# A change to a kernel

A Trainium2 kernel in raw Bass. Each change is traced through the code before it is run; then its result is given, and at the end why.

## The inputs

From the reference program:

~~~python
D_MODEL = 2048
BATCH = 1
SEQ = 256
DEPTH = 1
N_MIXERS = 2
N_HEADS = 16
HEAD_DIM = 128
N_KV_GROUPS = 4
HEADS_PER_GROUP = N_HEADS // N_KV_GROUPS
CMP_BLOCK = 32
CMP_STRIDE = 16
CMP_HIDDEN = 2 * HEAD_DIM
SEL_BLOCK = 64
SEL_TOPK = 16
WINDOW = 512
Q_BLOCK = 128
N_GATES = 3
KV_WIDTH = N_KV_GROUPS * HEAD_DIM
NSA_IN_COLS = N_HEADS * HEAD_DIM + 6 * KV_WIDTH + N_GATES * N_HEADS
REL_BUCKETS = 32
REL_MAX_DIST = 128
SSM_GROUP = 16
SSM_GROUPS = D_MODEL // SSM_GROUP
SSM_STATE = 64
D_FF = ((8 * D_MODEL + 2) // 3 + 255) // 256 * 256
N_NSA_LAYERS = (DEPTH + N_MIXERS - 1) // N_MIXERS
N_S5_LAYERS = DEPTH // N_MIXERS
RMS_EPS = 1e-6
NEG_INF = -1e30
FORCE_SCORE = 1e9
MIX_WIDTH = D_MODEL
BLOCK = 128
EPS = 1e-6
SWA_HEADS = 16
SWA_KV_HEADS = 2
SWA_HEAD_DIM = 64
SWA_GROUP = SWA_HEADS // SWA_KV_HEADS
WINDOW_2 = 128
MLA_HEADS = 8
MLA_Q_RANK = 384
MLA_KV_RANK = 128
MLA_NOPE_DIM = 128
MLA_ROPE_DIM = 64
MLA_V_DIM = 128
MLA_QK_DIM = MLA_NOPE_DIM + MLA_ROPE_DIM
def setup_inputs(seed=0):
    out = dict(first_inputs(seed))
    for name, value in second_inputs(seed + 1).items():
        if name != "x":
            out[name + "_2"] = value
    return out
def setup_inputs(seed=0):
    import zlib
    import numpy as np
    out = dict(_drawn_inputs(seed))
    spreads = {}
    factors = {'mix_norm_g': 7.388,
     'ffn_norm_g': 4.024,
     'final_norm_g': 2.806,
     'cmp_pos_k': 8.0,
     'b_mod_2': 3.729,
     'attn_norm_g_2': 8.0,
     'swa_sinks_2': 45.867,
     'rel_bias_2': 3.033,
     'mla_q_norm_g_2': 8.0,
     'mla_kv_norm_g_2': 8.0,
     'mlp_norm_g_2': 6.159,
     'final_norm_g_2': 7.775}
    for name, (base, spread) in spreads.items():
        noise = np.random.default_rng([zlib.crc32(name.encode()), seed]).standard_normal(out[name].shape)
        drawn = base * np.exp(spread * noise) if base else spread * noise
        out[name] = __import__('jax').numpy.asarray(drawn.astype(out[name].dtype))
    for name, factor in factors.items():
        out[name] = (out[name] * factor).astype(out[name].dtype)
    return out
~~~

## The kernel

This version passes the check below. Parts that the changes do not touch are left out, as marked.

~~~python
import math
from collections import deque
import numpy as np
import concourse.bass as bass
from concourse import mybir
F32 = mybir.dt.float32
F32R = mybir.dt.float32r
ALU = mybir.AluOpType
ACT = mybir.ActivationFunctionType
AX_X = mybir.AxisListType.X
S = 256
D = 2048
KT = D // 128
FF1 = 5632
FF2 = 8192
NEG = -1e30
EPS = 1e-6
NRAW = 4
KB = 1024
BASE = 16 * KB + 128
IN_NAMES = [
    "x", "rel_bias", "mix_norm_g", "ffn_norm_g", "final_norm_g", "nsa_w_in", "nsa_w_out",
# ... lines 23 to 32 left out
    def onehot(dist, far):
        t = np.zeros((33, len(dist)), np.float32)
        for i, d in enumerate(dist):
            if 0 <= d < far:
                t[bucket[d], i] = 1.0
            else:
                t[32, i] = 1.0
        return t
# ... lines 41 to 54 left out
WIDE = [("w", 0, 0, 0, 2 * S), ("w", 128, 1, 0, 2 * S)]
TOK512 = [("t0", 0, 0, 0, 512), ("t1", 0, 1, 0, 512)]
CMP = [("c", 0, 0, 0, 256)]
class Plan:
    def __init__(self):
        self.slabs, self.chunks, self.parts, self.order = [], [], [], []
        self.loads = []
        self.bank_turn = {}
        self.bank_count = {b: 0 for b in range(4, 8)}
    def slab(self, kind, arg, w, row0, kts, c0, ncol, groups, x, per=None, base=0):
        per = per or max(1, min(8, 2048 // ncol))
        s = dict(tail={("down1z", 12): 1, ("out2", 12): 1, ("down2z", 12): 2}.get((kind, arg), 0), i=len(self.slabs), kind=kind, arg=arg, w=w, row0=row0, kts=kts, c0=c0, nc=ncol,
                 groups=groups, x=x, base=base, reg=len(self.slabs) % 2)
        s["list"] = [(s, k, min(per, kts - k), k + per >= kts) for k in range(0, kts, per)]
        self.slabs.append(s)
        return s
    def queue(self, *together):
        for i in range(max(len(s["list"]) for s in together)):
            for s in together:
                if i < len(s["list"]):
                    n = len(self.chunks)
                    _, _, nk, last = s["list"][i]
                    self.chunks.append(s["list"][i])
                    h = (nk + 1) // 2
                    for a, z in ((0, h), (h, nk)):
                        if z > a:
                            self.parts.append((n, a, z))
                    s["end"] = len(self.parts)
    def mix(self, some, others):
        pairs = zip([c for s in some for c in s["list"]], [c for s in others for c in s["list"]])
        for pair in pairs:
            for c in pair:
                n = len(self.chunks)
                self.chunks.append(c)
                h = c[2] // 2
                self.parts += [(n, 0, h), (n, h, c[2])]
    def uses(self, unit, *banks):
        for b in banks:
            self.bank_turn[unit, b] = self.bank_count[b]
            self.bank_count[b] += 1
    def put(self, *unit):
        self.order.append(unit)
BANKS_OF = {"toep": (5, 7), "gates": (5,), "kcc": (4,), "vcc": (5,), "cscore": (6,), "cturn": (6,), "cmpturn": (4,),
            "scores": (4, 5), "turn": (6,), "values": (7,), "modt": (7,), "vrows": (5,), "xturn": (4, 5), "rowcast": (6,)}
def make_plan():
    P = Plan()
    slab, queue, put = P.slab, P.queue, P.put
# ... lines 102 to 120 left out
    def down(kind, w, row0, kts, x, pair=False):
        new = [slab(kind, 4 * i, w, row0, kts, 512 * i, 512, TOK512, x) for i in range(4)]
        if pair:
            queue(new[0], new[1])
        else:
            queue(new[0])
            queue(new[1])
        queue(new[2])
        queue(new[3])
        return new
# ... lines 131 to 148 left out
    W = "w_in_2"
    sl_qa = [slab("qa", i, W, 0, KT, 256 * i, 256, WIDE, "h4", per=4) for i in range(2)]
    sl_ka = slab("ka", 0, W, 0, KT, 1024, 256, [("f", 0, 0, 0, S), ("f", 128, 0, 256, S)], "h4")
    sl_qa += [slab("qa", i, W, 0, KT, 256 * i, 256, WIDE, "h4") for i in range(2, 4)]
    sl_cq = slab("cq", 0, W, 0, KT, 1280, 384, [("f", 0, 0, 0, S), ("f", 128, 0, 256, S), ("f", 256, 1, 0, S)], "h4", per=4)
    sl_ckv = slab("ckv", 0, W, 0, KT, 1664, 192, [("f", 0, 0, 0, S), ("f", 64, 0, 256, S)], "h4")
    queue(sl_qa[0], sl_qa[1])
    for s in (sl_ka, sl_qa[2], sl_qa[3], sl_cq, sl_ckv):
# ... lines 157 to 169 left out
    for pi, (s0, n) in enumerate(((0, 12), (12, 10), (22, 10))):
        up = [slab("relu", j, "w_ff1_2", 0, KT, 256 * (s0 + j), 256, WIDE, "h6", per=4 if s0 + j < 2 else None)
              for j in range(n)]
        for j, s in enumerate(up):
# ... lines 174 to 198 left out
            s["x0"] = xt
            xt += 2
            s["free"] = ("x", xt)
        else:
            count[s["reg"]] += 1
            s["free"] = (s["reg"], count[s["reg"]])
    side, later, every = deque(), [], []
    st = dict(split=0, cursor=0, rate=1, due=0.0, parts=0, held=[], owed=0, gemv=0.0, credit=0.0, acc_busy=False)
    have = {"h1": 0, "h2": 0, "h3": 0, "h5": 0, "row": 0, "rstd": False}
    unscaled = []
    normed = {"h4": 0, "h6": 0}
    flushing = []
    gemvs = deque()
    for p in range(6):
        gemvs.extend([(p, k) for k in range(16)] + [None, None])
    def unit(*u):
        P.uses(u, *BANKS_OF.get(u[0], ()))
        if u[0] == "ssq":
            if u[1] == 0:
                P.uses(("sum", 0), 6)
        elif u[0] == "latent":
            P.uses(("sum", 3 + u[1]), 6)
        put(*u)
        if u[0] == "xturn" and u[1] == "h3":
            have["h3"] = u[2] + 4
        if u[0] == "rowcast":
            have["row"] = u[1]
        if u == ("rstd", 0):
            have["rstd"] = True
            while unscaled:
                put("feat", unscaled.pop(0))
    def load(what, i):
        P.loads.append((what, i))
        put("load", len(P.loads) - 1)
        return len(P.loads) - 1
    def split():
        if st["split"] < len(P.parts):
            u = st["split"]
            n, a, _ = P.parts[u]
            if a == 0:
                load("w", n)
            put("split", u)
            st["split"] += 1
    def step():
        u = side.popleft()
        if u is None:
            return
        if callable(u):
            u()
        else:
            unit(*u)
    def flush_later():
        todo = later[:]
        later.clear()
        for u in todo:
            unit(*u)
    def tick():
        st["due"] += st["rate"]
        while st["due"] >= 1:
            st["due"] -= 1
            if side:
                step()
    def drain():
        while side:
            step()
    def next_gemv():
        if not gemvs:
            return
        g = gemvs.popleft()
        if g is None:
            return
        while st["acc_busy"]:
            step()
        load("g", g)
        put("gemv", *g)
        if g[1] == 15:
            st["acc_busy"] = True
            for q in range(4):
                side.extend([None] * (5 if q == 0 else 2) + [lambda q=q, p=g[0]: modt(p, q)])
    def modt(p, q):
        unit("modt", p, q)
        if q == 3:
            st["acc_busy"] = False
            if p in (1, 4):
                put("factors", p // 4)
    def x_ready(s, k):
        x = s["x"]
        if x in normed:
            c, second = k // 4 * 4, s["arg"] == 1
            while normed[x] < (min(KT, c + 4 + 2 * second + (2 if k % 4 >= 2 else 0)) if s["arg"] < 2 else KT):
                put("norm", x, normed[x])
                normed[x] += 1
        elif x in ("h2", "h3", "h5"):
            while have[x] <= k:
                step()
    def ssq(j):
        put("square", j)
        later.append(("ssq", j))
    def row_half(s, h):
        put("half", s["i"], h)
        if s["kind"] == "down1z":
            put("gainhalf", s["arg"], h)
        else:
            put("sqhalf", 2 if s["kind"] == "out2" else 3, s["arg"], h)
    def finish_by_halves(s):
        which = {"down1z": "h4", "out2": "h6", "down2z": None}[s["kind"]]
        row_half(s, 0)
        if which is None:
            put("stat4", 0)
            put("store", 0)
        for j, (n, kk) in enumerate(st["held"]):
            put("mm2", n, kk)
            if which and j == 2:
                P.uses(("xturn", which, 12), 4, 5)
                put("turnhalf", which, 12, 0)
        st["held"].clear()
        row_half(s, 1)
        if which is None:
            put("stat4", 1)
            put("store", 1)
            return
        put("turnhalf", which, 12, 1)
        put("stat", 2 if which == "h4" else 3)
        unit("rowcast", 2 if which == "h4" else 3)
        put("turnout", which, 12)
        st["owed"] = 2
    def finish_slab(s):
        kind, m0 = s["kind"], s["arg"]
        if kind == "cmp":
            put("cmpend", m0)
            side.extend([None, ("cmpturn", m0), None, ("gelu", m0)])
            return
        if kind == "silu" and s["hid"] == 0:
            while have["row"] < 1:
                step()
        put("evac", s["i"])
        if kind in ("kc", "vc", "ks", "kw", "q"):
            if have["rstd"]:
                put("feat", s["i"])
            else:
                unscaled.append(s["i"])
        if kind == "gl":
            side.extend([None, ("gates",)])
        elif kind == "ka":
            side.extend([None, ("vrows",)])
        elif kind == "out1":
            put("sumsq", 0, m0)
            side.extend([None] * 3 + [("xturn", "h3", m0)])
            if m0 == 12:
                side.extend([None] * 2 + [("stat", 1)] + [None] * 4 + [("rowcast", 1)])
        elif kind == "down1z":
            put("gained", m0)
            side.extend([None] * 3 + [("xturn", "h4", m0)])
        elif kind == "out2":
            put("sumsq", 2, m0)
            side.extend([None] * 6 + [("xturn", "h6", m0)])
        elif kind == "down2z":
            put("sumsq", 3, m0)
# ... lines 357 to 416 left out
    def run(*ss):
        for _ in range(sum(len(s["list"]) for s in ss)):
            run_chunk()
# ... lines 420 to 422 left out
    side.extend([None, lambda: ssq(0), None, lambda: ssq(1), None, None, None, flush_later,
                 lambda: ssq(2), lambda: ssq(3), None, None, flush_later,
                 ("rstd", 0), ("xload",), ("cols",), ("toep",)])
    st["gemv"], st["credit"] = 0.4, -0.8
    every.extend([None] * 4)
# ... lines 428 to 451 left out
    def hl_free(x, k):
        return hl_end[x] - (3 - k // 4 if x == "h2" else 0)
    P.hl_free = hl_free
    def flush(x):
        while got[x] and st["parts"] >= hl_free(x, got[x][0]):
            ks = [got[x].pop(0)]
            while got[x] and len(ks) < 4 and got[x][0] // 4 == ks[0] // 4:
                ks.append(got[x].pop(0))
            for k in ks:
                P.split_no[x, k] = st["splits"] + 1
            st["splits"] += 1
            if x == "h2":
                P.h2_splits = st["splits"]
            put("hsplit", x, ks[0], len(ks))
            have[x] = ks[-1] + 1
    st["splits"] = st["puts"] = 0
    flushing.append("h2")
    def branches(i):
        return 1 if i >= 24 else 2
# ... lines 471 to 473 left out
                def s0(i=i):
                    if i - 1 < n:
                        put("soft3", at + i - 1)
                    if i >= 2 and i - 2 < n:
                        unit("turn", at + i - 2, 0)
                side.append(s0)
            def s1(i=i):
                if i < n:
                    unit("scores", at + i)
                    put("soft1", at + i)
            side.append(s1)
            def s2(i=i):
                if 0 <= i - 2 < n and branches(at + i - 2) == 2:
                    unit("turn", at + i - 2, 1)
                if i < n:
                    put("soft2", at + i)
# ... lines 490 to 552 left out
    def __init__(self, e):
        self.e, self.seen = e, {}
    def wait_ge(self, sem, v):
        if v > self.seen.get(sem.num, 0):
            self.seen[sem.num] = v
            self.e.wait_ge(sem, v)
def build(nc, A, out):
    P = make_plan()
    ORDER, SLABS, CHUNKS, PARTS = P.order, P.slabs, P.chunks, P.parts
# ... lines 562 to 568 left out
    def sem(name):
        return nc.alloc_semaphore(name)
    def sb(name, shape, dt=F32, offset=None):
        size = int(np.prod(shape[1:])) * 4
        if offset is None:
            offset = at[0]
            at[0] += (size + 31) // 32 * 32
        return nc.alloc_sbuf_tensor_at("m_" + name, shape, dt, offset=offset)
# ... lines 577 to 584 left out
    rstd = sb("rstd", [128, S])
# ... lines 586 to 592 left out
    SK = sb("SK", [128, 8, 4])
# ... lines 594 to 608 left out
    X = sb("X", [128, 2, D], offset=big_at)
    HL = sb("HL", [128, KT, 2, S], F32R)
    HI, LO = HL[:, :, 0, :], HL[:, :, 1, :]
    RAW = [sb(f"RAW{i}", [128, 2048]) for i in range(NRAW)]
    WHI = [sb(f"WHI{i}", [128, 1024], F32R) for i in range(4)]
    WLO = [sb(f"WLO{i}", [128, 1024], F32R) for i in range(4)]
    acc_at = at[0]
    ACC = sb("ACC", [128, 2048])
    U = at[0]
    assert U + 76 * KB <= 229344, (U, 229344 - U)
    def un(name, shape, kb, dt=F32):
        return sb(name, shape, dt, offset=U + int(kb * KB))
    OH = un("OH", [33, 768], 16)
# ... lines 622 to 633 left out
    Z = un("Z", [128, 32, 60], 68)
    ZR = [un(f"ZR{i}", [128, 256], 60 + 4 * i) for i in range(2)]
    ZHL = [un(f"ZHL{i}", [128, 32, 2, 60], 32 * i, F32R) for i in range(2)]
# ... lines 637 to 639 left out
    HIDH = un("HIDH", [128, 24, S], 0, F32R)
    HIDL = un("HIDL", [128, 24, S], 24, F32R)
    H3 = un("H3", [128, KT, 2, S], 0, F32R)
    H3H, H3L = H3[:, :, 0, :], H3[:, :, 1, :]
    HXH = un("HXH", [128, 8, S], 32, F32R)
    HXL = un("HXL", [128, 8, S], 40, F32R)
    SA = [un(f"SA{i}", [128, 4, S], 48 + 4 * i) for i in range(2)]
    HT = [un(f"HT{i}", [128, 4, S], 56 + 4 * i) for i in range(2)]
    SQ = [un(f"SQ{i}", [128, 4, S], 64 + 4 * i) for i in range(2)]
    SR = [un(f"SR{i}", [128, S], 72 + i) for i in range(2)]
    GROW = un("GROW", [128, D], 64)
    JUNK = un("JUNK", [128, 512], 72)
    GATED = un("GATED", [128, 2, 512], 72)
    XG = un("XG", [128, 2, D], 0)
    XGT = un("XGT", [128, KT, S], 16)
# ... lines 655 to 657 left out
    CQH = un("CQH", [128, 4, S], 16, F32R)
    CQL = un("CQL", [128, 4, S], 20, F32R)
# ... lines 660 to 668 left out
    CQ = un("CQ", [128, 4, S], 48)
    CSQ = un("CSQ", [128, 4, S], 52)
# ... lines 671 to 674 left out
    YROW = un("YROW", [128, 2, D], 48)
# ... lines 676 to 678 left out
    region = [nc.alloc_psum_tensor(f"region{i}", [128, 2, 512], F32) for i in range(2)]
    bank = {i: nc.alloc_psum_tensor(f"bank{i}", [128, 512], F32) for i in range(4, 8)}
    ss = bank[6][:, 0:S]
    gate_rows = [nc.dram_tensor(n, [D], F32, kind="Internal").ap() for n in ("gate_out2", "gate_down2")]
    toep = [nc.dram_tensor(n, [16, 384], F32, kind="Internal").ap() for n in ("toepA", "toepB")]
# ... lines 684 to 697 left out
    p_kcc, p_vcc, p_cscore, p_cturn, p_scores, p_turn, p_values, p_modt, p_vrows, p_latent, p_xturn, p_row = [sem(n) for n in (
        "p_kcc", "p_vcc", "p_cscore", "p_cturn", "p_scores", "p_turn", "p_values", "p_modt", "p_vrows", "p_latent", "p_xturn", "p_row")]
    b_out = {b: sem(f"b_out{b}") for b in range(4, 8)}
# ... lines 701 to 707 left out
    v_nm, v_sk, v_step, v_p, v_hsplit, v_h3, v_hid, v_hidlo, v_ht, v_norm, v_gained, v_stat, v_spread = [sem(n) for n in (
        "v_nm", "v_sk", "v_step", "v_p", "v_hsplit", "v_h3", "v_hid", "v_hidlo", "v_ht", "v_norm", "v_gained", "v_stat", "v_spread")]
# ... lines 710 to 715 left out
    def halves(s):
        return [region[s["reg"]][:, b, :] for b in range(2)]
    def left(s):
        return region[s["reg"]][:, :, 0:S]
    def right(s):
        return region[s["reg"]][:, :, S:2 * S]
    def by_token(t, n):
        a = t[:, :]
        return bass.AP(tensor=a.tensor, offset=a.offset, ap=[list(a.ap[0]), [0, n], [1, S]])
    def spread(a, n):
        return bass.AP(tensor=a.tensor, offset=a.offset, ap=[list(d) for d in a.ap] + [[0, n]])
    def from_right(a, first, n, jump=1):
        return bass.AP(tensor=a.tensor, offset=a.offset + first, ap=[list(d) for d in a.ap[:-1]] + [[-jump, n]])
    def block_sums(half):
        return bank[4][:, 256:496].rearrange("p (m h c) -> p m h c", m=2, h=2)[:, :, half, :]
    def two(b):
        return b[:, :].rearrange("p (m s) -> p m s", m=2)
    def name_slab(kind, arg=0):
        return next(s for s in SLABS if s["kind"] == kind and s["arg"] == arg)
    def freed(kind, arg=0):
        s = name_slab(kind, arg)
        return free_sem[s["free"][0]], s["free"][1]
    def ready(kind, arg=0):
        s = name_slab(kind, arg)
        return v_feat, s["feat"]
    def turn_no(unit, b):
        return P.bank_turn[unit, b]
    def filled(unit, b):
        return P.bank_turn[unit, b] + 1
    def head_tile(i):
        return ("h2", i) if i < 16 else ("h5", i - 16)
    def turned(i, br):
        return 2 * i + br + 1 if i < 24 else 48 + i - 24 + 1
    def tensor_program(e):
        w = Waits(e)
        w.wait_ge(l_ident, 16)
        def bank_empty(unit, b):
            w.wait_ge(b_out[b], turn_no(unit, b))
        def tile_of(s, kx):
# ... lines 755 to 761 left out
            elif x in ("h2", "h5"):
# ... lines 763 to 765 left out
                else:
                    w.wait_ge(b_out[7], filled(("values", kx + (16 if x == "h5" else 0)), 7))
                xh, xl = HI[:, kx, :], LO[:, kx, :]
            elif x == "h3":
                w.wait_ge(b_out[4 + kx % 4 // 2], filled(("xturn", "h3", kx // 4 * 4), 4 + kx % 4 // 2))
                xh, xl = H3H[:, kx, :], H3L[:, kx, :]
            elif x in ("h4", "h6"):
                w.wait_ge(a_norm, kx + (1 if x == "h4" else 17))
                w.wait_ge(v_norm, kx + (1 if x == "h4" else 17))
                xh, xl = HI[:, kx, :], LO[:, kx, :]
            elif x in ("hid1", "hid2"):
# ... lines 777 to 888 left out
        def turn(i, br):
            q = (i if i < 16 else i - 16) % 3
            sp = SP1[q] if i < 16 else SP2[q]
            w.wait_ge(v_p, i + 1)
            w.wait_ge(b_out[6], turn_no(("turn", i, br), 6))
            for dst, src in ((0, 512 + 128 * br), (128, 256 * br), (256, 256 * br + 128)):
                tp = e.transpose(bank[6][:, dst:dst + 128], sp[:, src:src + 128], ident[:, :])
            tp.then_inc(p_turn, 1)
        def values(i):
# ... lines 898 to 902 left out
            if i < 16:
                g = i // 4
                w.wait_ge(*freed("vs"))
                w.wait_ge(*freed("vw"))
                w.wait_ge(b_out[5], filled(("vcc",), 5))
                w.wait_ge(b_out[6], filled(("turn", i, 1), 6))
                mm.append((o[:, 0:S], Vpad[:, i, :], PcT[:, g, :]))
                v = [lambda k, t=t: t[:, k, 128 * g:128 * g + 128] for t in (vs, vw)]
            elif i < 24:
                w.wait_ge(b_out[5], filled(("vrows",), 5))
                w.wait_ge(b_out[6], filled(("turn", i, 1), 6))
                v = [lambda k, par=par: Vpad2[:, (i - 16) // 4, par, k, :] for par in range(2)]
            else:
                w.wait_ge(b_out[6], filled(("turn", i, 0), 6))
                v = [lambda k: vb[:, k, 128 * (i - 24):128 * (i - 24) + 128]]
            for br, vv in enumerate(v):
# ... lines 919 to 923 left out
        def sum_of_squares(j):
            w.wait_ge(v_set, 1)
            w.wait_ge(o_sr, j + 1)
            if j == 0:
                bank_empty(("sum", 0), 6)
            e.matmul(ss, ones[:, :], SR[j % 2][:, :], start=j == 0, stop=j == 3, skip_group_check=True)
            for h in range(2):
                mm = e.matmul(bank[6][:, S + h:S + h + 1], SR[j % 2][:, 128 * h:128 * h + 128], ones[:, 0:1],
                              start=False, stop=j == 3, skip_group_check=True)
            mm.then_inc(p_ssq, 1)
        def rows_turned(which, m0, halves=(0, 1)):
# ... lines 935 to 946 left out
        for name, *arg in ORDER:
# ... lines 948 to 964 left out
            elif name == "rowcast":
                r, = arg
                bank_empty(("rowcast", r), 6)
                for h in range(2):
                    w.wait_ge(v_spread, 2 * r - 1 + h)
                    tp = e.transpose(bank[6][:, 128 * h:128 * h + 128], std[:, 128 * h:128 * h + 128], ident[:, :])
                tp.then_inc(p_row, 1)
            elif name == "toep":
                bank_empty(("toep",), 5)
# ... lines 974 to 1004 left out
            elif name == "cscore":
                g, = arg
                w.wait_ge(b_out[4], filled(("kcc",), 4))
                w.wait_ge(*ready("q", 2 * g + 1))
                bank_empty(("cscore", g), 6)
# ... lines 1010 to 1042 left out
    def quarter(which, m0, h):
        if which == "h4":
            return v_gained, m0 // 2 + h + 1
        return v_x, name_slab("out1" if which == "h3" else "out2", m0)["x0"] + h + 1
    def product_no(x, m):
        return (m + 1 if m < 2 else m // 2 + 2) + (9 if x == "h6" else 0)
    def turned_no(which, m0):
        return {"h3": 0, "h4": 4, "h6": 8}[which] + m0 // 4 + 1
    def hid_buffers_free(w, s):
        h = s["hid"]
        if h < 12:
            w.wait_ge(p_part, P.out1_end)
        elif h < 22:
            w.wait_ge(p_part, P.down1_end[0])
        elif h < 34:
            w.wait_ge(p_part, P.out2_end)
        else:
            w.wait_ge(p_part, P.down2_end[0 if h < 44 else 1])
    def hid_tiles(s):
        k = 2 * s["arg"]
        if s["kind"] == "relu":
            return HIDH[:, k:k + 2, :], HIDL[:, k:k + 2, :]
        return (HI[:, k:k + 2, :], LO[:, k:k + 2, :]) if k < 16 else (HXH[:, k - 16:k - 14, :], HXL[:, k - 16:k - 14, :])
    def quarter_of(pair, h):
        return pair[h % 4 // 2][:, 2 * (h % 2):2 * (h % 2) + 2, :]
    def feat_tiles(s):
        k = 2 * s["arg"]
        return {"kc": kcT, "vc": vcT, "ks": ksT, "kw": kwT, "q": qT, "qa": qaT}[s["kind"]][:, k:k + 2, :]
    def softmax_parts(i):
        return [(br if blk else 2 + br, 256 * br if blk else 512 + 128 * br, 128 * (blk + 1), br, blk)
                for br in range(1 if i >= 24 else 2) for blk in (1, 0)]
    def unit_buffers(i):
        local = i if i < 16 else i - 16
        return local, (SP1 if i < 16 else SP2)[local % 3], stat[:, local % 3, :, :]
    def raw_of(what, index):
        n = load_no[what, index]
        return RAW[n % NRAW], l_raw[n % NRAW], 16 * (n // NRAW + 1)
    load_no = {x: n for n, x in enumerate(P.loads)}
    def sum_read(r):
        return b_out[6], filled(("sum", r), 6)
    roots = {("rstd", 0): 1, ("latent", 0): 3, ("latent", 1): 4}
    out_rows = out[0].rearrange("(t p) d -> p t d", p=128)
    def scalar_program(e):
# ... lines 1086 to 1089 left out
        e.activation(spare[:, :], ones[:, 0:1], ACT.Square)
        def root(dst, src, n):
            return e.activation(dst, src, ACT.Sqrt, bias=epsc[:, 0:1], scale=1.0 / n)
        def rope_swap(c, src, n):
            w.wait_ge(v_rope, c)
            for q in (2, 3):
                p = q ^ 1
                ins = e.activation(ropeX[32 * q:32 * q + 32, 0:n, :],
                                   src[32 * p:32 * p + 32, :].rearrange("p (h s) -> p h s", h=n), ACT.Copy)
            ins.then_inc(a_rope, 1)
        def evac(s):
# ... lines 1101 to 1129 left out
            elif kind == "glu":
                h = s["hid"]
                w.wait_ge(a_hid, h - 3)
                w.wait_ge(v_hidlo, h - 3)
                e.activation(quarter_of(HT, h), right(s), ACT.Copy).then_inc(a_right, 1)
            elif kind == "relu":
                h = s["hid"]
# ... lines 1137 to 1157 left out
            elif kind == "ukv":
                j = s["arg"]
                w.wait_ge(b_out[4], filled(("scores", 23), 4))
                e.activation(knT[:, 2 * j:2 * j + 2, :], two(reg[0]), ACT.Copy)
                e.activation(vb[:, :, 256 * j:256 * j + 256], reg[1][:, :].rearrange("p (t c) -> p t c", t=2),
                             ACT.Copy).then_inc(out_sem, 1)
        for u in ORDER:
# ... lines 1165 to 1183 left out
            elif name == "hid":
# ... lines 1185 to 1187 left out
                hid_buffers_free(w, s)
                e.activation(hid_tiles(s)[0], quarter_of(HT, h), ACT.Copy).then_inc(a_hid, 1)
            elif name == "cols":
                e.activation(cact[:, :], cols[:, 96:112], ACT.Silu).then_inc(a_cact, 1)
            elif name == "toep":
                w.wait_ge(p_toep, 1)
                e.activation(R16a[:, :], bank[5][0:16, 0:384], ACT.Copy).then_inc(b_out[5], 1)
                e.activation(R16b[:, :], bank[7][0:16, 0:384], ACT.Copy).then_inc(b_out[7], 1)
            elif name == "rstd":
                r, = arg
                w.wait_ge(p_ssq, 4)
                root(std[:, :], ss, D)
                root(stdc[:, :], bank[6][:, S:S + 2], D).then_inc(b_out[6], 1)
            elif name == "latsq":
                i, = arg
# ... lines 1203 to 1208 left out
            elif name == "latent":
# ... lines 1210 to 1212 left out
                w.wait_ge(v_rstd, roots[u] - 1)
                root(std[:, :], ss, (384, 128)[i]).then_inc(b_out[6], 1)
                w.wait_ge(v_lat, i + 1)
                e.activation(CQH[:, a:b, :], CQ[:, a:b, :], ACT.Copy).then_inc(a_lathi, 1)
# ... lines 1217 to 1245 left out
            elif name == "gelu":
                kv, = arg
                w.wait_ge(b_out[4], filled(("cmpturn", kv), 4))
                e.activation(hidT[:, kv, :, :], hidT[:, kv, :, :], ACT.Gelu_apprx_tanh).then_inc(a_gelu, 1)
            elif name == "kcc":
# ... lines 1251 to 1291 left out
            elif name == "hsplit":
                x, k, n = arg
                w.wait_ge(b_out[7], filled(("values", k + n - 1 + (16 if x == "h5" else 0)), 7))
                w.wait_ge(p_part, P.hl_free(x, k))
                src = qT if x == "h2" else qaT
                e.activation(HI[:, k:k + n, :], src[:, k:k + n, :], ACT.Copy).then_inc(a_hsplit, 1)
            elif name in ("xturn", "turnout"):
                which, m0 = arg
                w.wait_ge(p_xturn, turned_no(which, m0))
                if which == "h3":
                    w.wait_ge(p_values, 16)
                    w.wait_ge(a_hsplit, P.h2_splits)
                    w.wait_ge(v_hsplit, P.h2_splits)
                    for i in range(4):
                        m = m0 + i
                        e.activation(H3H[:, m, :], two(bank[4 + i // 2])[:, i % 2, :], ACT.Copy,
                                     scale=g_ffn[:, m:m + 1]).then_inc(a_h3, 1)
                else:
                    if which == "h6":
                        w.wait_ge(p_values, 32)
                    w.wait_ge(v_gates, 1 if which == "h4" else 2)
                    g = G1c if which == "h4" else G2c
                    for i in range(4):
                        m = m0 + i
                        ins = e.activation(XGT[:, m, :], two(bank[4 + i // 2])[:, i % 2, :], ACT.Copy, scale=g[:, m:m + 1])
                        if i % 2:
                            ins.then_inc(b_out[4 + i // 2], 1)
            elif name == "rowcast":
                r, = arg
                w.wait_ge(p_row, r)
                e.activation(rstd[:, :], bank[6][:, 0:S], ACT.Copy).then_inc(b_out[6], 1)
            elif name in ("sumsq", "sqhalf"):
                stage, m0, *hs = arg
                hs = hs or (0, 1)
                kind = {0: "out1", 2: "out2", 3: "down2z"}[stage]
                junk = {0: JUNK, 2: JUNK2, 3: JUNK3}[stage]
                if stage == 0:
                    w.wait_ge(p_values, 16)
                elif stage == 2:
                    w.wait_ge(v_rope, 5)
                else:
                    w.wait_ge(p_part, P.down2_end[1])
                for h in hs:
                    w.wait_ge(v_x, name_slab(kind, m0)["x0"] + h + 1)
                    w.wait_ge(a_sumsq, {0: 0, 2: 24, 3: 32}[stage] + m0 // 2 + h)
                    e.activation(junk[:, :], X[:, h, 128 * m0:128 * m0 + 512], ACT.Square,
                                 accum_out=sums[:, stage, h, m0 // 4:m0 // 4 + 1]).then_inc(a_sumsq, 1)
            elif name in ("gained", "gainhalf"):
                m0, *hs = arg
                for h in hs or (0, 1):
                    w.wait_ge(v_x, name_slab("down1z", m0)["x0"] + h + 1)
                    w.wait_ge(a_sumsq, 8 + m0 + 2 * h)
                    e.activation(JUNK[:, :], X[:, h, 128 * m0:128 * m0 + 512], ACT.Square,
                                 accum_out=sums[:, 0, h, m0 // 4:m0 // 4 + 1]).then_inc(a_sumsq, 1)
                    w.wait_ge(a_sumsq, 9 + m0 + 2 * h)
                    w.wait_ge(v_gained, m0 // 2 + h + 1)
                    e.activation(JUNK[:, :], XG[:, h, 128 * m0:128 * m0 + 512], ACT.Square,
                                 accum_out=sums[:, 1, h, m0 // 4:m0 // 4 + 1]).then_inc(a_sumsq, 1)
            elif name == "stat":
                r, = arg
                w.wait_ge(v_stat, r)
                if r == 2:
                    e.activation(std2c[:, :], std2c[:, :], ACT.Sqrt, bias=eps2c[:, 0:1]).then_inc(a_std, 1)
                    root(stdc[:, :], total[:, 0, :], D).then_inc(a_std, 1)
                else:
                    root(stdc[:, :], total[:, 0, :], D).then_inc(a_std, 1)
            elif name == "final":
                m0, = arg
# ... lines 1360 to 1364 left out
            elif name == "norm":
                x, m = arg
                w.wait_ge(v_ht, product_no(x, m))
                w.wait_ge(p_part, P.ffn1_end if x == "h4" else P.out2_end)
                sh = mod[:, m:m + 1] if x == "h4" else mod[:, 48 + m:49 + m]
                e.activation(HI[:, m, :], HT[m % 8 // 4][:, m % 4, :], ACT.Identity, bias=sh).then_inc(a_norm, 1)
            elif name == "warm":
                e.activation(spare[:, :], epsc[:, :], ACT.Sqrt)
            elif name == "stat4":
                h, = arg
                w.wait_ge(v_stat, 4 + h)
                root(stdc[:, h:h + 1], total[:, 0, h:h + 1], D).then_inc(a_std, 1)
            elif name == "store":
                h, = arg
# ... lines 1379 to 1384 left out
    def vector_program(e):
# ... lines 1386 to 1392 left out
        def step(ins):
            ins.then_inc(v_step, 1)
            n_step[0] += 1
        def stepped():
            w.wait_ge(v_step, n_step[0])
        def rope_rest(c, src, n, dst, out_sem):
            w.wait_ge(a_rope, c + 1)
            w.wait_ge(l_rope, 48)
            for h in range(n):
                ins = e.tensor_tensor(ropeT[64:128, h, :], src[64:128, S * h:S * h + S], cosT[64:128, :], ALU.mult)
                if h == n - 1:
                    ins.then_inc(out_sem, 1)
                ins = e.tensor_tensor(ropeU[64:128, h, :], ropeX[64:128, h, :], sinT[64:128, :], ALU.mult)
            ins.then_inc(v_ropeout, 1)
            w.wait_ge(v_ropeout, c + 1)
            e.tensor_tensor(dst, ropeT[64:128, 0:n, :], ropeU[64:128, 0:n, :], ALU.add).then_inc(v_rope, 1)
# ... lines 1409 to 1432 left out
        def evac(s):
# ... lines 1434 to 1447 left out
            elif kind == "silu":
# ... lines 1449 to 1451 left out
                w.wait_ge(out_sem, s["free"][1])
                w.wait_ge(b_out[6], filled(("rowcast", 1), 6))
                e.tensor_tensor(sa, sa, by_token(rstd, 2), ALU.mult).then_inc(v_scaled, 1)
            elif kind == "glu":
                h = s["hid"]
                ht = quarter_of(HT, h)
                e.tensor_tensor(ht, left(s), ht, ALU.add).then_inc(out_sem, 1)
                w.wait_ge(out_sem, s["free"][1])
                e.tensor_tensor(ht, ht, by_token(rstd, 2), ALU.mult).then_inc(v_scaled, 1)
                w.wait_ge(v_scaled, 2 * h + 2)
                w.wait_ge(a_silu, h + 1)
                e.tensor_tensor(ht, ht, quarter_of(SA, h), ALU.mult).then_inc(v_hid, 1)
            elif kind == "relu":
# ... lines 1465 to 1471 left out
                w.wait_ge(v_norm, 32)
                e.scalar_tensor_tensor(quarter_of(HT, h), sa, 0.0, sa, ALU.max, ALU.mult).then_inc(v_hid, 1)
            elif kind == "ckv":
                w.wait_ge(o_zero, 3)
# ... lines 1476 to 1481 left out
        for u in ORDER:
# ... lines 1483 to 1520 left out
            elif name == "hid":
# ... lines 1522 to 1525 left out
                hid_buffers_free(w, s)
                e.tensor_tensor(lo, quarter_of(HT, h), hi.bitcast(F32), ALU.subtract).then_inc(v_hidlo, 1)
            elif name == "rstd":
                r, = arg
                w.wait_ge(*sum_read(r))
                e.reciprocal(rstdc[:, :], stdc[:, :])
                e.reciprocal(rstd[:, :], std[:, :]).then_inc(v_rstd, 1)
            elif name == "latent":
                i, = arg
                ms, gcols = (((0, 1, 2), gq), ((3,), gkv))[i]
                w.wait_ge(*sum_read(3 + i))
                e.reciprocal(rstd[:, :], std[:, :]).then_inc(v_rstd, 1)
                w.wait_ge(v_rstd, roots[u])
                for j, m in enumerate(ms):
# ... lines 1540 to 1556 left out
            elif name == "modt":
# ... lines 1558 to 1562 left out
                if q == 3:
                    w.wait_ge(b_out[7], filled(u, 7))
                    sl = slice(16 * p, 16 * p + 16)
                    e.tensor_tensor(mod[:, sl], mod[:, sl], bmod[:, sl], ALU.add).then_inc(v_mod, 1)
# ... lines 1567 to 1586 left out
            elif name == "cscore":
# ... lines 1588 to 1599 left out
                ins.then_inc(b_out[6], 1)
                w.wait_ge(b_out[6], filled(u, 6))
                e.tensor_reduce(c4[:, 0, 0, :], pv[0], AX_X, ALU.max)
                step(e.tensor_reduce(c4[:, 0, 1, :], pv[1], AX_X, ALU.max))
# ... lines 1604 to 1616 left out
                stepped()
                w.wait_ge(b_out[5], filled(("gates",), 5))
                step(e.tensor_tensor(c4[:, 1, :, :], c4[:, 3, :, :], gates[:, 0, 4 * g:4 * g + 4, 0:2].rearrange("p h b -> p b h"),
                                     ALU.mult))
# ... lines 1621 to 1624 left out
            elif name == "soft1":
# ... lines 1626 to 1641 left out
                for j, o, n, br, blk in softmax_parts(i):
# ... lines 1643 to 1652 left out
                    if br == (1 if i < 24 else 0):
                        ins.then_inc(b_out[5 if blk else 4], 1)
                w.wait_ge(b_out[4], filled(("scores", i), 4))
                some = slice(0, 4) if i < 24 else slice(0, 3, 2)
                e.tensor_scalar(stt[:, 1, some], stt[:, 0, some], -1.0, None, ALU.mult).then_inc(v_nm, 1)
# ... lines 1658 to 1660 left out
            elif name == "soft3":
# ... lines 1662 to 1670 left out
                if i < 16:
                    w.wait_ge(b_out[5], filled(("gates",), 5))
                    step(e.tensor_tensor(stt[:, 3, :], stt[:, 3, :], gates[:, 1, i, :], ALU.mult))
                    stepped()
# ... lines 1675 to 1684 left out
            elif name == "hsplit":
                x, k, n = arg
                w.wait_ge(b_out[7], filled(("values", k + n - 1 + (16 if x == "h5" else 0)), 7))
                w.wait_ge(p_part, P.hl_free(x, k))
                w.wait_ge(a_hsplit, P.split_no[x, k])
# ... lines 1690 to 1753 left out
                e.reciprocal(rstdc[:, h:h + 1], stdc[:, h:h + 1]).then_inc(v_rstd, 1)
            elif name == "atload":
                w.wait_ge(l_tabs, 64)
                for j in range(4):
                    ins = e.tensor_copy(SK[:, :, j], sinkr[:, j % 2:16:2])
                ins.then_inc(v_sinks, 1)
            elif name == "factors":
                i, = arg
                w.wait_ge(v_mod, (2, 5)[i])
                g, c, own = ((G1c, 16, g_att2), (G2c, 64, g_mlp2))[i]
                e.scalar_tensor_tensor(g[:, :], mod[:, c:c + 16], 1.0, own, ALU.add, ALU.mult).then_inc(v_gates, 1)
            elif name == "norm":
                x, m = arg
                base, sh = (0, 0) if x == "h4" else (16, 48)
                def low(k):
                    w.wait_ge(a_norm, base + k + 1)
                    e.scalar_tensor_tensor(LO[:, k, :], HT[k % 8 // 4][:, k % 4, :], mod[:, sh + k:sh + k + 1],
                                           HI[:, k, :].bitcast(F32), ALU.add, ALU.subtract).then_inc(v_norm, 1)
                if x == "h4":
                    w.wait_ge(a_hid, 22)
                    w.wait_ge(v_hidlo, 22)
                    w.wait_ge(p_part, P.ffn1_end)
                else:
                    w.wait_ge(p_part, P.out2_end)
                    w.wait_ge(p_values, 32)
                if m == 1 or m % 2 == 0:
                    n = 1 if m < 2 else 2
                    w.wait_ge(b_out[6], filled(("rowcast", 2 if x == "h4" else 3), 6))
                    w.wait_ge(b_out[4 + m % 4 // 2], filled(("xturn", x, m // 4 * 4), 4 + m % 4 // 2))
                    if m >= 8:
                        w.wait_ge(a_norm, base + m - 6)
                        w.wait_ge(v_norm, base + m - 6)
                    e.tensor_tensor(HT[m % 8 // 4][:, m % 4:m % 4 + n, :], XGT[:, m:m + n, :], by_token(rstd, n),
                                    ALU.mult).then_inc(v_ht, 1)
                if m > 0:
                    low(m - 1)
                if m == KT - 1:
                    low(m)
            elif name == "store":
                h, = arg
                w.wait_ge(v_rstd, 5 + h)
                for m0 in (0, 4, 8):
                    y = YROW[:, h, 128 * m0:128 * m0 + 512]
                    w.wait_ge(v_yg, m0 // 2 + h + 1)
                    e.tensor_scalar(y, y, rstdc[:, h:h + 1], None, ALU.mult).then_inc(v_store, 1)
    def gpsimd_program(e):
        w = Waits(e)
        sk = A["swa_sinks_2"][0]
        e.dma_start(OH[:, :], A["c_onehot"]).then_inc(l_tabs, 16)
        e.dma_start(rela[0:32, :], A["rel_bias"]).then_inc(l_tabs, 16)
        e.dma_start(relb[0:32, :], A["rel_bias_2"]).then_inc(l_tabs, 16)
        e.dma_start(sinkr[:, :], bass.AP(tensor=sk.tensor, offset=sk.offset, ap=[[0, 128], [1, 16]])).then_inc(l_tabs, 16)
        e.dma_start(w2[:, 0, :, :], A["cmp_w2_k"][0].rearrange("(k p) n -> p k n", p=128)).then_inc(l_w2, 16)
        e.dma_start(w2[:, 1, :, :], A["cmp_w2_v"][0].rearrange("(k p) n -> p k n", p=128)).then_inc(l_w2, 16)
        n_step = [0]
        def step(ins):
            ins.then_inc(o_step, 1)
            n_step[0] += 1
            w.wait_ge(o_step, n_step[0])
        def row_of(a):
            return bass.AP(tensor=a.tensor, offset=a.offset, ap=[[0, 128], [1, D]])
        def from_table(t, h0, n):
            return bass.AP(tensor=t.tensor, offset=t.offset + 1 + h0 * 384, ap=[[1, 128], [384, n], [1, 256]])
        for name, *arg in ORDER:
            if name == "table_out":
                t, c = arg
                w.wait_ge(b_out[5], filled(("toep",), 5))
                w.wait_ge(b_out[7], filled(("toep",), 7))
                w.wait_ge(p_part, part_end[c - 1])
                e.dma_start(toep[t], (R16a, R16b)[t][:, :]).then_inc(l_table[t], 16)
# ... lines 1824 to 1866 left out
            elif name == "out" and arg == [31]:
                w.wait_ge(p_values, 32)
                w.wait_ge(l_gate[0], 16)
                e.dma_start(GROW[:, :], row_of(gate_rows[0])).then_inc(l_row[1], 16)
            elif name == "rowcast" and arg == [3]:
                w.wait_ge(v_x, name_slab("out2", 12)["x0"] + 2)
                w.wait_ge(l_gate[1], 16)
# ... lines 1874 to 1880 left out
            elif name == "qrzero":
                w.wait_ge(v_ht, product_no("h4", 15))
                e.dma_start(cosT[:, :], A["c_cos"]).then_inc(l_rope, 16)
                e.dma_start(causal[:, :], A["c_causal"]).then_inc(l_rope, 16)
# ... lines 1885 to 1892 left out
    def chunk_of(t, first, cells):
        return bass.AP(tensor=t.tensor, offset=t.offset + first, ap=[[cells, 128], [1, cells]])
# ... lines 1895 to 1928 left out
        def _(e):
            tensor_program(e)
        @block.scalar
        def _(e):
            scalar_program(e)
        @block.vector
        def _(e):
            vector_program(e)
        @block.gpsimd
        def _(e):
            gpsimd_program(e)
        @block.sync
        def _(e):
            sync_program(e)
def lay_out(inputs):
    arrays = {n: np.ascontiguousarray(inputs[n]) for n in IN_NAMES}
    P = make_plan()
# ... lines 1946 to 1964 left out
def kernel(**inputs):
# ... lines 1966 to 1970 left out
    A = {}
    for name, a in arrays.items():
        A[name] = nc.dram_tensor(f"in_{name}", a.shape, F32, kind="ExternalInput").ap()
    out = nc.dram_tensor("out_y", (1, S, D), F32, kind="ExternalOutput").ap()
# ... lines 1975 to 1978 left out
~~~

## The check

Each version is built for the chip and then run in the instruction-level simulator with its race detector on. The run must end, and the outputs must be finite and agree with the reference within bounds. A version can fail by a data race, a semaphore race, a deadlock, NaN or inf, wrong values, a read of memory that it has not written, or a refusal by the build. The simulator fills memory that was never written with NaN and refuses most reads of bytes that still belong to an earlier tile.

## Change 1, to the kernel above

~~~diff
--- before.py
+++ after.py
@@ -288,6 +288,8 @@
             while normed[x] < (min(KT, c + 4 + 2 * second + (2 if k % 4 >= 2 else 0)) if s["arg"] < 2 else KT):
                 put("norm", x, normed[x])
                 normed[x] += 1
+                if normed[x] == 4:
+                    put("turnout", x, 12)
         elif x in ("h2", "h3", "h5"):
             while have[x] <= k:
                 step()
@@ -320,7 +322,6 @@
         put("turnhalf", which, 12, 1)
         put("stat", 2 if which == "h4" else 3)
         unit("rowcast", 2 if which == "h4" else 3)
-        put("turnout", which, 12)
         st["owed"] = 2
     def finish_slab(s):
         kind, m0 = s["kind"], s["arg"]
@@ -1778,12 +1779,18 @@
                     w.wait_ge(p_values, 32)
                 if m == 1 or m % 2 == 0:
                     n = 1 if m < 2 else 2
-                    w.wait_ge(b_out[6], filled(("rowcast", 2 if x == "h4" else 3), 6))
+                    r = 2 if x == "h4" else 3
+                    root = by_token(rstd, n)
+                    if m < 2:
+                        w.wait_ge(p_row, r)
+                        root = bank[6][:, 0:S].rearrange("p (m s) -> p m s", m=1)
+                    else:
+                        w.wait_ge(b_out[6], filled(("rowcast", r), 6))
                     w.wait_ge(b_out[4 + m % 4 // 2], filled(("xturn", x, m // 4 * 4), 4 + m % 4 // 2))
                     if m >= 8:
                         w.wait_ge(a_norm, base + m - 6)
                         w.wait_ge(v_norm, base + m - 6)
-                    e.tensor_tensor(HT[m % 8 // 4][:, m % 4:m % 4 + n, :], XGT[:, m:m + n, :], by_token(rstd, n),
+                    e.tensor_tensor(HT[m % 8 // 4][:, m % 4:m % 4 + n, :], XGT[:, m:m + n, :], root,
                                     ALU.mult).then_inc(v_ht, 1)
                 if m > 0:
                     low(m - 1)
~~~

### Trace

1. The diff, hunk by hunk.
- Hunk 1 (`x_ready`): `put("turnout", x, 12)` is added right after the fourth `norm` unit (m = 3) for x = "h4", "h6". It touches the order of ScalarE work, XGT[:, 12:16], banks 4 and 5, b_out[4], b_out[5].
- Hunk 2 (`finish_by_halves`): the `turnout` after `rowcast` is removed.
- Hunk 3 (vector `norm`): for m < 2 the second operand is `bank[6][:, 0:S]` instead of `rstd`, and the wait is `p_row >= r` instead of `b_out[6] >= filled(("rowcast", r), 6)`. For m >= 2 nothing changes.

2. Who writes the new operand. Tensor `rowcast`: two `e.transpose(bank[6][:, 128*h:128*h+128], std[...], ident)`, then `tp.then_inc(p_row, 1)`. Columns 0..255 are written, which is all of `0:S`. Rowcasts run as r = 1, 2, 3, so p_row reaches r after rowcast r. The increment sits on the second transpose only; the Trainium skill, "PSUM — Partial Sum Buffer", states that matmuls start and complete in program order, so both halves have landed. With r = 2 for h4 and r = 3 for h6, the read follows the write.

3. Values and legality. ScalarE made `rstd` by `e.activation(rstd[:, :], bank[6][:, 0:S], ACT.Copy)`, a plain copy, so bank 6 holds the same fp32 numbers. For m = 0 and m = 1, n = 1: out HT[0][:, m:m+1, :] is [128, 1, 256], XGT[:, m:m+1, :] is [128, 1, 256], root after `rearrange(..., m=1)` is [128, 1, 256]. One input lies in PSUM, one in SBUF, within the limit of one PSUM tensor input for VectorE. Shapes and values agree.

4. Who else touches bank 6 at that moment? Scalar `rowcast`:
`w.wait_ge(p_row, r)`
`e.activation(rstd[:, :], bank[6][:, 0:S], ACT.Copy).then_inc(b_out[6], 1)`.
Vector `norm`, h4, m = 0, lists its waits: a_hid 22, v_hidlo 22, p_part ffn1_end, p_row 2, and `b_out[4] >= filled(("xturn","h4",0), 4)`. Does any of them follow the ScalarE copy? a_hid and v_hidlo come from the first feed-forward, before rowcast 2. The xturn for m0 = 0 was queued after the first down1z slab, and its b_out[4] increment came long before. None follows the copy.

5. The reverse direction. The ScalarE copy waits on p_row alone; it waits for no VectorE semaphore. So both engines are released by the same increment, p_row = 2, and both read bank 6, columns 0..255, all 128 partitions, all four quadrants. The old line `wait_ge(b_out[6], filled(("rowcast", r), 6))` kept VectorE behind the copy, and it is now only in the `else` branch.

6. Is read beside read a fault? The Trainium skill, "PSUM — Partial Sum Buffer", states that any two different engines on one bank and quadrant at once raise `PSUM_COLLISION`, a ScalarE read with a VectorE read included, and that colliding readers mostly get wrong data. ScalarE's copy and VectorE's product for m = 0 are unordered on bank 6: a bank conflict. Between p_row and the product VectorE has only waits already met, apart from its own `stat` work, of which the part that feeds v_spread precedes the transposes. The overlap is likely in time as well as unordered on paper.

7. m = 1. `p_row >= 2` is already seen; `b_out[4]` is the same value. The product on HT[0][:, 1] is issued before `low(0)` and its wait `a_norm >= 1`. It is a second unordered read of bank 6. From m = 2 the wait on b_out[6] holds, and `rstd` is read after the copy.

8. The next TensorE write into bank 6. `bank_empty` waits `b_out[6] >= turn_no`, and the rowcast turn is closed by ScalarE's copy alone, which now says nothing about VectorE's two reads. After rowcast 2 the printed users are `("sum", 3)` for the latents and `turn` 16 onward; these depend on slabs that consume h4, whose `tile_of` waits `v_norm >= kx + 1`, incremented by `low(k)` after the products, through a_norm and v_ht. A chain probably exists, but the latent matmul is left out, so it is not confirmed. After rowcast 3 no later user of bank 6 is printed.

9. The moved `turnout`: is it placed once and early enough? `normed[x]` passes 4 exactly once per x. First slab, arg 0, k = 0: bound min(16, 0+4+0+0) = 4, so norm 0..3 and then turnout. The first use of its output is m = 12: `b_out[4] >= filled(("xturn", x, 12), 4)`, and m = 14 uses b_out[5]; both come later in ORDER. The turn numbers come from `P.uses(("xturn", which, 12), 4, 5)` in `finish_by_halves`, unchanged, and `put` adds no count.

10. A cycle? ScalarE order is now rowcast, norm 0..3, turnout, norm 4.... Norm m waits `v_ht >= product_no`: 1, 2, 3, 3 for m = 0..3 (h4). VectorE products 0, 1, 2 wait on p_row, b_out[6], b_out[4] (xturn 0) and, for m = 2, `b_out[4 + 2 % 4 // 2]` = b_out[5] of xturn 0. None needs turnout 12. Turnout waits `p_xturn >= turned_no("h4", 12)` = 4 + 3 + 1 = 8, `v_gates >= 1`; the `turnhalf` units precede in ORDER. For h6: product numbers 10, 11, 12, 12, turned_no 12, v_gates 2. TensorE users of banks 4 and 5 wait on b_out counts and so wait for the later turnout; a cycle would need one such unit between `rowcast` and norm 3 that norm 0..3 depend on, and they depend on no TensorE work after rowcast. The printed lines give no deadlock.

11. Buffers around the later turnout. XGT lies at U + 16 KiB to U + 32 KiB (16 × 256 × 4 bytes); m = 12..15 is U + 28 to 32 KiB. Its writes move later, still ahead of the readers that wait on b_out[4], b_out[5]. HT (56 to 64 KiB) and HI do not overlap it. `run_chunk` and `rows_turned` are left out and are not guessed at. No memory is added.

12. Weighing. Values, shapes, counts and the moved turnout hold on the printed lines. The fault is in steps 4 to 7: on every schedule nothing orders ScalarE's `rstd` copy and VectorE's products for m = 0, 1 on bank 6, both freed by p_row = 2. It is first met at the h4 norm and again at h6 with p_row = 3. A later TensorE overwrite of bank 6 is only a possibility and ranks below. The forecast is a PSUM bank conflict reported as a data race.

Verdict before the run: it fails with a data race (chance of passing: 10 in 100).

### Result

The version failed with a data race.

~~~text
PsumBankConflict: PSUM bank conflict (core 0): DVE READ(bank6) and the earlier Activation READ(bank6) both use PSUM bank 6, partitions 0-31, and nothing orders them: the earlier instruction is Activation instruction #731 and engine DVE is only synchronized with Activation instructions through #730.
Prior Instruction I-14953 : ACT Activation wait:S[p_row]>=2 out=[dt.float32@m_rstd_57_set:[[256, 128], [1, 256]]] in=[dt.float32@bank6_set:[[512, 128], [1, 256]], 0, 1, 0] func=ActivationFunctionType.Copy  update:S[b_out6]++1
Current Instruction I-18944 : DVE TensorTensor wait:S[b_out4]>=26 out=[dt.float32@m_HT0_125_set:[[1024, 128], [1, 256]]] in=[dt.float32@m_XGT_135_set:[[4096, 128], [1, 256]], dt.float32@bank6_set:[[512, 128], [1, 256]]] op=AluOpType.mult  update:S[v_ht]++1
~~~

## Trying a fix

Steps 4 to 6 found it: Activation #731 is the `rstd` copy after `p_row` 2, and the DVE product, waiting `b_out4` 26, knows only #730. The copy must follow both direct products; ScalarE's `norm` 1, already behind `v_ht` 2 or 11, supplies that for both rowcasts.

~~~diff
--- before.py
+++ after.py
@@ -1320,6 +1320,7 @@
             elif name == "rowcast":
                 r, = arg
-                w.wait_ge(p_row, r)
-                e.activation(rstd[:, :], bank[6][:, 0:S], ACT.Copy).then_inc(b_out[6], 1)
+                if r == 1:
+                    w.wait_ge(p_row, r)
+                    e.activation(rstd[:, :], bank[6][:, 0:S], ACT.Copy).then_inc(b_out[6], 1)
             elif name in ("sumsq", "sqhalf"):
                 stage, m0, *hs = arg
@@ -1368,4 +1369,7 @@
                 w.wait_ge(v_ht, product_no(x, m))
                 w.wait_ge(p_part, P.ffn1_end if x == "h4" else P.out2_end)
+                if m == 1:
+                    w.wait_ge(p_row, 2 if x == "h4" else 3)
+                    e.activation(rstd[:, :], bank[6][:, 0:S], ACT.Copy).then_inc(b_out[6], 1)
                 sh = mod[:, m:m + 1] if x == "h4" else mod[:, 48 + m:49 + m]
                 e.activation(HI[:, m, :], HT[m % 8 // 4][:, m % 4, :], ACT.Identity, bias=sh).then_inc(a_norm, 1)
~~~

Products 0 and 1 finish before the copy, and product 2 waits for its `b_out[6]` increment, so reads and later bank reuse are ordered. `low(0)` needs only ScalarE's `norm` 0, so the printed waits form no cycle. Each rowcast still adds one count, and no space is added. The main risk is a left-out unit that needs the copy before `norm` 1, or a fault of the moved `turnout`; passing is likelier. Chance of passing: 85 in 100.

The patched version passed the check.

The pass confirms that the patch cures the fault: the copy now follows both direct products, and the left-out units that the forecast feared brought no failure. The patched version was not run on a chip. Both direct reads and the moved `turnout` stay; what is given up is the copy's earlier place: it stood before ScalarE's `norm` 0 and could run beside the two products, and it now stands after `norm` 0, where product 2 has to wait for it. Both h4 and h6 are mended, though no run tested either alone.

## Why change 1 failed

The deciding rule comes from the Trainium skill, "PSUM — Partial Sum Buffer": two engines on one bank and quadrant at once collide, read against read included, with status 1004 and mostly wrong data. Before the change this product read `rstd` in SBUF, behind the wait on `b_out[6]`, and never touched the bank. On a chip the fault would show whenever the reads overlap (not run).

The trace in hindsight. Steps 4 to 6 decided it. Step 8's list of the users of bank 6 after rowcast 2 is incomplete: it leaves out the transposes of rowcast 3, and it names `("sum", 3)` without `("sum", 4)`; this does not touch the verdict. The counts of steps 9 to 11 recompute. Step 6's likely overlap in time, step 8's chain and step 10's absence of a cycle rested partly on left-out lines (VectorE's `stat`, the latent matmul, `run_chunk`). The patched version keeps the moved `turnout`, which supports steps 9 to 11 in the simulator. Step 8's doubt stays open for the failing version, whose run stopped at the earlier conflict; in the patched version `b_out[6]` rises for rowcasts 2 and 3 only after VectorE's reads, which closes it.

To carry over. When an operand is moved from an SBUF copy to the PSUM bank it was copied from, list every other engine that touches that bank in the same 32-partition quadrants, readers included, and check that a wait, or a chain of waits, orders each access with the new one. A producer increment on which two engines both wait does not by itself order them with each other.
